# A change to a kernel

A Trainium2 kernel in raw Bass. Each change is traced through the code before it is run; then its result is given, and at the end why.

## The inputs

From the reference program:

~~~python
D_MODEL = 1024
BATCH = 1
SEQ = 128
DEPTH = 2
DEC_BATCH = 1
DEC_SEQ = 1024
PAST_LEN = 128
GRID_W = 64
HEAD_DIM = 64
ATT_HEADS = 8
ATT_KV_HEADS = 2
ATT_GROUP = ATT_HEADS // ATT_KV_HEADS
ATT_WIDTH = ATT_HEADS * HEAD_DIM
KV_WIDTH = ATT_KV_HEADS * HEAD_DIM
M_HEADS = 4
M_DIM = 64
M_WIDTH = M_HEADS * M_DIM
G_GROUPS = 4
G_WIDTH = D_MODEL - ATT_WIDTH - M_WIDTH
CHUNK = 128
Q_BLOCK = 128
D_FF = 4 * D_MODEL
ROPE_BASE = 10000.0
EPS = 1e-6
DEEPNORM_ALPHA = (2 * DEPTH) ** 0.25
DEEPNORM_BETA = (8 * DEPTH) ** -0.25
PROJ_SIZES = (ATT_WIDTH, KV_WIDTH, KV_WIDTH, M_WIDTH, M_WIDTH, M_WIDTH, M_WIDTH, 4 * M_HEADS, G_WIDTH, G_WIDTH)
PROJ_WIDTH = ATT_WIDTH + 2 * KV_WIDTH + 4 * M_WIDTH + 4 * M_HEADS + 2 * G_WIDTH
kernel_name = "hybrid_diffusion_prefix_step"
_drawn_inputs = setup_inputs
def setup_inputs(seed: int = 0) -> dict:
    key = jax.random.key(seed)
    ks = jax.random.split(key, 32)
    nrm = lambda k, shape, s: jax.random.normal(k, shape, jnp.float32) * s
    D = D_MODEL
    gate_off = jnp.array([0.0, 3.0, 0.0, 3.0], jnp.float32)[None, :, None]
    return {
        "x_prompt": nrm(ks[0], (BATCH, SEQ, D), 1.0),
        "x_sample": nrm(ks[1], (DEC_BATCH, DEC_SEQ, D), 1.0),
        "c": nrm(ks[2], (DEC_BATCH, D), 1.0),
        "cache_attn_k": nrm(ks[3], (DEC_BATCH, DEPTH, PAST_LEN, ATT_KV_HEADS, HEAD_DIM), 1.0),
        "cache_attn_v": nrm(ks[4], (DEC_BATCH, DEPTH, PAST_LEN, ATT_KV_HEADS, HEAD_DIM), 1.0),
        "state_mlstm_C": nrm(ks[5], (DEC_BATCH, DEPTH, 2, M_HEADS, M_DIM, M_DIM), 0.1),
        "state_mlstm_n": nrm(ks[6], (DEC_BATCH, DEPTH, 2, M_HEADS, M_DIM), 0.1),
        "state_mlstm_m": nrm(ks[7], (DEC_BATCH, DEPTH, 2, M_HEADS), 0.5),
        "c_ctx": nrm(ks[8], (D,), 1.0),
        "w_mod": nrm(ks[9], (DEPTH, D, 6 * D), 0.5 * D ** -0.5),
        "b_mod": nrm(ks[10], (DEPTH, 6 * D), 0.1),
        "w_in": nrm(ks[11], (DEPTH, D, PROJ_WIDTH), D ** -0.5),
        "q_norm_g": 1.0 + nrm(ks[12], (DEPTH, HEAD_DIM), 0.1),
        "k_norm_g": 1.0 + nrm(ks[13], (DEPTH, HEAD_DIM), 0.1),
        "mlstm_gate_b": gate_off + nrm(ks[14], (DEPTH, 4, M_HEADS), 0.3),
        "gmlp_ln_g": 1.0 + nrm(ks[15], (DEPTH, G_WIDTH), 0.1),
        "gmlp_ln_b": nrm(ks[16], (DEPTH, G_WIDTH), 0.02),
        "gmlp_ws": nrm(ks[17], (DEPTH, G_GROUPS, CHUNK, CHUNK), CHUNK ** -0.5),
        "gmlp_bs": 1.0 + nrm(ks[18], (DEPTH, G_GROUPS, CHUNK), 0.1),
        "w_out": nrm(ks[19], (DEPTH, D, D), DEEPNORM_BETA * D ** -0.5),
        "ln1_g": 1.0 + nrm(ks[20], (DEPTH, D), 0.1),
        "ln1_b": nrm(ks[21], (DEPTH, D), 0.02),
        "w_ff1": nrm(ks[22], (DEPTH, D, D_FF), D ** -0.5),
        "w_ff2": nrm(ks[23], (DEPTH, D_FF, D), DEEPNORM_BETA * D_FF ** -0.5),
        "ln2_g": 1.0 + nrm(ks[24], (DEPTH, D), 0.1),
        "ln2_b": nrm(ks[25], (DEPTH, D), 0.02),
    }
def setup_inputs(seed=0):
    import zlib
    import numpy as np
    out = dict(_drawn_inputs(seed))
    spreads = {}
    factors = {'cache_attn_k': 8.0,
     'cache_attn_v': 8.0,
     'state_mlstm_C': 8.0,
     'state_mlstm_n': 8.0,
     'state_mlstm_m': 8.0,
     'q_norm_g': 8.0,
     'gmlp_ln_g': 3.964,
     'gmlp_ln_b': 8.0,
     'gmlp_bs': 4.636}
    for name, (base, spread) in spreads.items():
        noise = np.random.default_rng([zlib.crc32(name.encode()), seed]).standard_normal(out[name].shape)
        drawn = base * np.exp(spread * noise) if base else spread * noise
        out[name] = jnp.asarray(drawn.astype(out[name].dtype))
    for name, factor in factors.items():
        out[name] = (out[name] * factor).astype(out[name].dtype)
    return out
~~~

## The kernel

This version passes the check below. Parts that the changes do not touch are left out, as marked.

~~~python
from contextlib import ExitStack
import numpy as np
import concourse.bass as bass
from concourse import mybir
ALU = mybir.AluOpType
ACT = mybir.ActivationFunctionType
AX = mybir.AxisListType
F32 = mybir.dt.float32
F32R = mybir.dt.float32r
P = 128
D = 1024
KT = D // P
SEQ = 128
DEC_SEQ = 1024
NS = DEC_SEQ // P
NT = NS + 1
TOK = NT * P
GRP = 3 * P
# ... lines 19 to 33 left out
ZQ, ZK, ZV = 0, 0, 128
# ... lines 35 to 37 left out
RAW = 4
ROWS = 36
VE = HD + 1
PV = 2 * VE
# ... lines 42 to 48 left out
START = 8
NSLOT = 11
NCH = 4
CHUNKS = NL * 3 * NCH
# ... lines 53 to 55 left out
def ring_order():
    def group(n):
        return [("w", n * SLOTS + j) for j in range(SLOTS)]
    out, m = [], NCH
    def chunks(n):
# ... lines 61 to 63 left out
        return [("m", c * KT + k) for c in range(m - n, m) for k in range(KT)]
# ... lines 65 to 73 left out
AT = {e: i for i, e in enumerate(RING)}
C_ID, C_MF, C_MB, C_BM, C_SEL, C_SELP = 0, 128, 256, 384, 514, 514 + 8 * 128
NCONST = C_SELP + 4 * 128
def hidden_blocks():
    out = []
    for m in range(HC // P):
        for ks in (range(KT // 2), range(KT // 2, KT)) if m in (0, 3) else (range(KT),):
            out += [(m, g, ks) for g in range(3)]
    return out
def first_blocks():
    lower, upper = range(KT // 2), range(KT // 2, KT)
    out = [(0, 0, lower), (0, 1, lower), (0, 0, upper), (0, 1, upper), (0, 2, range(KT))]
# ... lines 86 to 117 left out
def build(nc, x_in, cond, w_mod, m_slots, b_mod, w_slots, consts, rope, cache_k, cache_v, state0, row_in,
          qk_g, gln, ws_t, bs_t, ln_gb, y_out, k_out, v_out, c_out, n_out, m_out):
    x1_dram = nc.dram_tensor("x1_dram", (NT, P, D), F32, kind="Internal").ap()
    zq_dram = nc.dram_tensor("zq_dram", (NT, P, W), F32, kind="Internal").ap()
    zk_dram = nc.dram_tensor("zk_dram", (NT, P, W), F32, kind="Internal").ap()
    gate_dram = nc.dram_tensor("gate_dram", (NL, 2, 2, D), F32, kind="Internal").ap()
    with ExitStack() as ctx:
# ... lines 125 to 128 left out
        a_m = a_a + 2 * KT * TOK * 4
# ... lines 130 to 144 left out
        hf = put("hf", [3, D])
        modw = put("modw", [2, KT, W])
# ... lines 147 to 154 left out
        hf2 = put("hf2", [2, D])
# ... lines 156 to 174 left out
        hi = put("hi", [KT, TOK], F32R)
        lo = put("lo", [KT, TOK], F32R)
# ... lines 177 to 236 left out
        sc = put("sc", [KT, 2])
        sce = put("sce", [KT, 2])
        condt = put("condt", [KT, 2])
# ... lines 240 to 264 left out
        modb0 = put("modb0", [NCH, P])
# ... lines 266 to 268 left out
        ps = ctx.enter_context(nc.psum_tensor("ps", [P, 8, 512], F32))
        def sem(name):
            return ctx.enter_context(nc.semaphore(name))
        names = """passed const_ld mk_done mod_b_ld mod_b0_ld mod_st mod_ready silu_e mod_ps mod_row mod_tp mod_col phase_end
            w_hi_done w_lo_done w_used
            xT_ps hf_done hi_done h_done row_ld
# ... lines 275 to 283 left out
        S = dict((n, sem(n)) for n in names)
# ... lines 285 to 289 left out
        X_BANKS = ((3, 4), (5, 7))
# ... lines 291 to 328 left out
        def ff_chunks(l, i):
            if l:
                return []
            return [m for m in range(3 * NCH + FF_CHUNKS * i, 3 * NCH + FF_CHUNKS * (i + 1)) if m < CHUNKS]
        def stored(l):
            return 16 * 4 * NCH * (l + 1)
        def kind_of(m):
            return m // NCH % 3
        def split_hi(act, L, g, prev, js=range(SLOTS)):
# ... lines 338 to 344 left out
        def split_lo(dve, L, g, js=range(SLOTS)):
            for j in js:
                dve.wait_ge(S["w_hi_done"], slot(L, g, j) + 1)
                dve.tensor_tensor(w_lo[:, j, :], w_raw[:, j % RAW, :], w_hi[:, j, :].bitcast(F32),
                                  ALU.subtract).then_inc(S["w_lo_done"], 1)
        def col(L, which, kind, kt, g):
            c = which * 32 + (kind * 2 + kt // 4) * 8 + g * 4 + kt % 4
            return modc[:, c:c + 1]
# ... lines 353 to 356 left out
        def _(sp):
# ... lines 358 to 362 left out
            for n in range(2):
                sp.wait_ge(S["mod_ps"], KT * (n + 1))
                sp.dma_start(modw[:, n], w_mod[2 + n]).then_inc(mod_w_ld[n], 16)
            for j in range(3):
                sp.dma_start(acc[:, 3 * j:3 * j + 3], x_in[3 * j:3 * j + 3].rearrange("t p d -> p t d")).then_inc(x_ld[j], 16)
            for i, (kind, n) in enumerate(RING):
                if i >= RAW:
                    before, k = RING[i - RAW]
                    sp.wait_ge(S["w_lo_done" if before == "w" else "mod_ps"], k + 1)
                src = w_slots[n] if kind == "w" else m_slots[n - NCH * KT]
                sp.dma_start(w_raw[:, i % RAW, :], src).then_inc(w_ld[i % RAW], 16)
        @block.gpsimd
        def _(pool):
            pool.memset(half[:], -0.5)
            pool.sem_inc(S["h_done"], START)
            pool.sem_inc(S["sum_done"], START)
            pool.dma_start(modb0[:], b_mod[0:NCH].rearrange("c p f -> p c f")).then_inc(S["mod_b0_ld"], 16)
            pool.wait_ge(S["mk_done"], 1)
            pool.memset(ones[:], 1.0)
            def bias_of(m):
                if m > NCH:
                    pool.wait_ge(S["mod_row"], m)
                pool.dma_start(modb[:], b_mod[m]).then_inc(S["mod_b_ld"], 16)
            def gates_out(m):
                l, c = m // (3 * NCH), m % NCH
                pool.wait_ge(S["mod_row"], m + 1)
                own(pool)
                for j in range(4):
                    o = (j % 2) * W + c * P
                    pool.dma_start(gate_dram[l, j // 2, :, o:o + P], modr[32 * j:32 * j + 2, :]).then_inc(S["mod_st"], 16)
            def rstd(L, k, ap, n):
                pool.wait_ge(S["pow_in"], 3 * L + k + 1)
                return pool.tensor_tensor(ap, ap, half[:, 0:NT * n].rearrange("p (a b) -> p a b", b=n), ALU.pow)
            def deviation(n, t):
                r = rs[:, t:t + 1]
                pool.wait_ge(S["ln_sq"], n + 1)
# ... lines 399 to 412 stand in the diff
                pool.memset(qbd[:], 0.0).then_inc(S["ml_zero"], 1)
                pool.memset(vext[:], 1.0).then_inc(S["ml_zero"], 1)
                for m in range(NCH, 3 * NCH) if L == 0 else ():
                    bias_of(m)
                    if kind_of(m) == 2:
                        gates_out(m)
                pool.wait_ge(S["row_free"], L + 1)
                own(pool)
                pool.dma_start(cs[:, 0], state0[L]).then_inc(S["cs_ld"], 16)
                pool.memset(cs[:, 9], 0.0).then_inc(S["ml_zero"], 1)
                def spill(s_):
                    pool.wait_ge(S["z_done"], START + 45 * L + 27 + s_ + 1)
                    own(pool)
                    dst = zq_dram if s_ < NT else zk_dram
                    pool.dma_start(dst[s_ % NT], stg[:, s_ % 2]).then_inc(S["sp_out1" if s_ % 2 else "sp_out0"], 16)
                for s_ in range(2 * NT):
                    spill(s_)
                pool.wait_ge(S["z_ps"], START + 45 * (L + 1))
                own(pool)
                pool.dma_start(wst[:], ws_t[L]).then_inc(S["gm_ld"], 16)
                pool.dma_start(bst[:], bs_t[L]).then_inc(S["gm_ld"], 16)
                pool.dma_start(glnb[:], gln[L]).then_inc(S["gm_ld"], 16)
                pool.wait_ge(S["sp_out0"], 16 * NT * (L + 1))
                pool.wait_ge(S["sp_out1"], 16 * NT * (L + 1))
                pool.dma_start(vn[:], zk_dram[:, :, 2 * P:W].rearrange("t p d -> p t d")).then_inc(S["gm_ld"], 16)
                pool.dma_start(kvz[:], zk_dram[:, :, 0:2 * P].rearrange("t p d -> p t d")).then_inc(S["zk_ld"], 16)
                pool.wait_ge(S["cs_ready"], L + 1)
                own(pool)
                for d in range(2):
                    for h in range(MH):
                        part = slice((h % 2) * HD, (h % 2) * HD + HD)
                        pool.dma_start(c_out[L, d, h], cs[part, 10, d, h // 2, 0:HD]).then_inc(S["st_out"], 16)
                        pool.dma_start(n_out[L, d, h], cs[part, 10, d, h // 2, HD:VE]).then_inc(S["st_out"], 16)
                    pool.dma_start(m_out[L, d], mrow[32 * d:32 * d + MH, 3, NS:NT]).then_inc(S["st_out"], 16)
# ... lines 447 to 482 left out
                def step(t, g, nk, pk, nn, prep):
                    G, E, B, A = counts(L, t, g)
                    def added(k):
                        pool.wait_ge(S["ex_done"], START + E + k + 1)
                        pool.wait_ge(S["sum_done"], START + A + k - 1) if k > 1 else pool.wait_ge(S["pv_done"], START + B - PASSES)
                        pool.tensor_tensor(psm[:, g], psm[:, g] if k > 1 else pr[:, 0], pr[:, k], ALU.add).then_inc(S["sum_done"], 1)
# ... lines 489 to 513 left out
                pool.wait_ge(S["xT_ps"], 2 * NT * (L + 1))
                own(pool)
                pool.memset(acc[:], 0.0).then_inc(S["acc_zero"], 1)
                for m in range(3 * NCH, CHUNKS) if L == 0 else ():
# ... lines 518 to 544 left out
        def _(act):
# ... lines 546 to 548 left out
            act.activation(sce[:], condt[:], ACT.Exp, scale=-1.0).then_inc(S["silu_e"], 1)
            act.copy(idr[:], ident[:])
            act.copy(mkr[:], maskt[:]).then_inc(S["mk_done"], 1)
            def hi_of(t, src, count):
                act.wait_ge(S["hf_done"], START + count + 1)
                act.copy(hi[:, :, bass.ds(t * P, P)], src.rearrange("p (k c) -> p k c", c=P)).then_inc(S["hi_done"], 1)
            def squares(n, t, x, out):
                act.wait_ge(S["ln_mu"], n + 1)
                act.drain()
                act.activation(out, x, ACT.Square, bias=nmean[:, t:t + 1], accum_out=rs[:, t:t + 1]).then_inc(S["ln_sq"], 1)
            def modulated(L, t):
                n, u = 2 * NT * L + NT + t, t % 2
                act.wait_ge(S["xT_ps"], n + 1)
                act.wait_ge(S["h_done"], START + n - 1)
                for kt in range(KT // 2, KT):
                    act.activation(hf2[:, u, kt * P:(kt + 1) * P], ps[:, X_BANKS[u][1], (kt % 4) * P:(kt % 4 + 1) * P], ACT.Identity,
                                   bias=col(L, 1, 0, kt, int(t < NS)), scale=col(L, 1, 1, kt, int(t < NS)))
                act.drain()
                hi_of(t, hf2[:, u], n)
            def z_tile(L, c, t, dst, src):
                act.wait_ge(S["z_ps"], START + 45 * L + 9 * c + t + 1)
                act.copy(dst, src).then_inc(S["z_done"], 1)
            def values_m(L, n, done):
                act.copy(vexts[n % 2][:, :, 0:HD], z[:, n, ZVM:ZVM + 256].rearrange("p (h e) -> p h e", e=HD)).then_inc(S[done], 1)
            def states_v(L, n):
                act.wait_ge(S["z_done"], START + 45 * L + 18 + n + 1)
                act.wait_ge(S["u_ps"], START + NT * L + n - 1)
                if n == 0:
                    act.wait_ge(S["ml_zero"], 3 * L + 2)
                if n == 1:
                    act.wait_ge(S["row_free"], L + 1)
                    act.copy(vext2[:, :, HD:VE], ones[:, 0:MH].unsqueeze(2))
                values_m(L, n, "u_v")
            def weights(L, n, d):
                N = NT * L + n
                if d == 0:
                    act.wait_ge(S["u_ps"], START + NT * (L + 1))
                    act.wait_ge(S["m_num"], START + N - 1)
                    values_m(L, n, "m_st")
                else:
                    act.wait_ge(S["m_fin"], START + N - 1)
                    act.activation(ogs[n % 2][:], z[:, n, ZOM:ZOM + 256], ACT.Exp, scale=-1.0).then_inc(S["m_og"], 1)
                act.wait_ge(S["m_D"], START + 2 * N + d + 1)
                for h in range(MH):
                    ins = act.activation(wts[n % 2][:, d, h], ps[:, 3, h * P:(h + 1) * P], ACT.Exp,
# ... lines 594 to 601 stand in the diff
                act.wait_ge(S["row_ld"], 16 * L + 16)
                for g in range(3):
                    act.wait_ge(S["g_ps"], 3 * L + g + 1)
                    act.activation(ri[:, g * GRP:(g + 1) * GRP], ps[0:ROWS, 4 + g, 0:GRP], ACT.Identity, bias=rcon[:, 0:1])
                    ins = act.activation(rf[:, g * GRP:(g + 1) * GRP], ps[64:64 + ROWS, 4 + g, 0:GRP], ACT.Identity, bias=rcon[:, 1:2])
                ins.then_inc(S["gr_done"], 1)
                def turn(c):
                    split_hi(act, L, c + 1, (S["z_ps"], START + 45 * L + 9 * c + 9))
                for t in range(NT):
                    if t == NT - 1:
                        turn(0)
                    z_tile(L, 0, t, z[:, t, ZUG:ZUG + 256], ps[:, t % 2, 0:256])
                act.wait_ge(S["abs_row"], L + 1)
                act.activation(r_b[:], r_b[:], ACT.Exp, scale=-1.0)
                act.drain()
                act.activation(r_b[:], r_b[:], ACT.Ln, bias=1.0).then_inc(S["act_row"], 1)
                for t in range(NT):
                    if t == NT - 1:
                        turn(1)
                    z_tile(L, 1, t, z[:, t, 0:W], ps[:, (1 + t) % 2, :])
                    if t == 4:
                        act.wait_ge(S["dve_row"], L + 1)
                        act.activation(rf[:], rf[:], ACT.Exp)
                        act.activation(r_r[:], r_r[:], ACT.Exp)
                    if t == 5:
                        act.activation(r_d[:], r_d[:], ACT.Exp, scale=-1.0)
                        act.activation(mrow[:, 4], mrow[:, 4], ACT.Exp).then_inc(S["act_row"], 1)
                for t in range(NT):
                    if t == NT - 1:
                        turn(2)
                    z_tile(L, 2, t, z[:, t, W:2 * W], ps[:, t % 2, :])
                    states_v(L, t)
                for s_ in range(2 * NT):
# ... lines 635 to 644 left out
                for t in range(NT):
                    act.activation(vn[:, t], vn[:, t], ACT.Identity, bias=nbias[:, t:t + 1],
                                   scale=rs[:, t:t + 1]).then_inc(S["gm_x"], 1)
# ... lines 648 to 650 left out
                for v in range(HKV):
# ... lines 652 to 654 left out
                    ins = act.copy(vst[:, v, 9, 0:HD], kvz[:, NS, ZV + c:ZV + c + HD])
                ins.then_inc(S["v_st"], 1)
                with act.Fori(0, 5) as i:
                    for u in range(2):
                        n = 10 * L + 2 * i + u
                        k2 = bass.ds((2 * i + u) * P, P)
# ... lines 661 to 701 left out
                for t in range(NT):
                    act.wait_ge(S["yT_ps"], NT * L + t + 1)
                    for k in range(2):
                        ins = act.copy(hi[:, 4 * k:4 * k + 4, t * P:(t + 1) * P],
                                       ps[:, X_BANKS[t % 2][k], :].rearrange("p (a b) -> p a b", b=P))
                    ins.then_inc(S["y_hi"], 1)
# ... lines 708 to 744 left out
        def _(dve):
            dve.memset(modr[:], 0.0)
            for n in ("hf_done", "u_done", "m_qk", "m_sw", "m_fin", "gm_vn", "k_lo",
# ... lines 748 to 750 left out
            dve.tensor_scalar(sce[:], sce[:], 1.0, None, ALU.add)
            dve.drain()
            dve.reciprocal(sce[:], sce[:])
            dve.drain()
            dve.tensor_tensor(sc[:], sce[:], condt[:], ALU.mult).then_inc(S["mod_ready"], 1)
            def mod_rows(m, bank):
                dve.wait_ge(S["mod_ps"], KT * (m + 1))
                if m < NCH:
                    dve.wait_ge(S["mod_b0_ld"], 16)
                else:
                    dve.wait_ge(S["mod_b_ld"], 16 * (m - NCH + 1))
                if m:
                    before = [n for n in range(m) if kind_of(n) < 2]
                    dve.wait_ge(S["mod_tp"], len(before))
                    if kind_of(m - 1) == 2:
                        dve.wait_ge(S["mod_st"], 64 * (m - len(before)))
                own(dve)
                b = modb0[:, m] if m < NCH else modb
                for j in range(4):
                    r = slice(32 * j, 32 * j + 2)
                    ins = dve.tensor_tensor(modr[r, :], ps[r, bank, m % NCH * P:(m % NCH + 1) * P], b[r, :], ALU.add)
                ins.then_inc(S["mod_row"], 1)
            def mod_columns(m, bank):
                k, c = kind_of(m), m % NCH
                dve.wait_ge(S["mod_tp"], len([n for n in range(m + 1) if kind_of(n) < 2]))
                for j in range(4):
                    o = 32 * k + 8 * j + c
                    src = ps[:, bank, 32 * j:32 * j + 2]
                    if j < 2:
                        ins = dve.tensor_copy(modc[:, o:o + 5:4], src)
                    else:
                        ins = dve.tensor_scalar(modc[:, o:o + 5:4], src, 1.0, None, ALU.add)
                ins.then_inc(S["mod_col"], 1)
# ... lines 784 to 797 stand in the diff
                dve.drain()
                dve.tensor_scalar(nmean[:, t:t + 1], a, b, -1.0 / D, ALU.add, ALU.mult).then_inc(S["ln_mu"], 1)
            def normal(n, t, x, weights, done):
                dve.wait_ge(S["ln_sq"], n + 1)
                dve.scalar_tensor_tensor(x, x, nmean[:, t:t + 1], w_row(weights, 0), ALU.add, ALU.mult)
                dve.drain()
                dve.wait_ge(S["ln_rstd"], n + 1)
                dve.scalar_tensor_tensor(x, x, rs[:, t:t + 1], w_row(weights, 1), ALU.mult, ALU.add).then_inc(done, 1)
            def modulate2(L, t):
                n, u = 2 * NT * L + NT + t, t % 2
                dve.wait_ge(S["xT_ps"], n + 1)
                dve.wait_ge(S["h_done"], START + n - 1)
                for kt in range(KT // 2):
                    ins = dve.tensor_scalar(hf2[:, u, kt * P:(kt + 1) * P], ps[:, X_BANKS[u][0], kt * P:(kt + 1) * P],
                                            col(L, 1, 1, kt, int(t < NS)), col(L, 1, 0, kt, int(t < NS)), ALU.mult, ALU.add)
                ins.then_inc(S["hf_done"], 1)
# ... lines 814 to 822 stand in the diff
                        mod_rows(NCH + i, 3)
                        if kind_of(NCH + i) < 2:
                            mod_columns(NCH + i, 2)
                for part in range(3):
                    modulation(0, part)
                split_lo(dve, L, 1)
                dve.wait_ge(S["gr_done"], L + 1)
                dve.scalar_tensor_tensor(r_b[:], rf[:], -1.0, rf[:], ALU.mult, ALU.max).then_inc(S["abs_row"], 1)
                dve.memset(r_r[:], 1.0)
                dve.memset(r_d[:], 0.0)
                dve.memset(r_m[:], 0.0)
                dve.memset(mrow[:], 0.0)
                dve.drain()
                dve.memset(r_r[:, 0:TOK:P], 0.0)
                dve.wait_ge(S["act_row"], 2 * L + 1)
                dve.scalar_tensor_tensor(rf[:], rf[:], 0.0, r_b[:], ALU.min, ALU.subtract)
                dve.drain()
                F, Bk = slice(0, MH), slice(32, 32 + MH)
                dve.tensor_tensor_scan(r_b[F], r_r[F], rf[F], 0.0, ALU.mult, ALU.add)
                dve.tensor_tensor_scan(r_b[Bk, ::-1], r_r[Bk], rf[Bk, ::-1], 0.0, ALU.mult, ALU.add)
                dve.drain()
                dve.tensor_copy(r_d[F, P:DEC_SEQ:P], r_b[F, P - 1:DEC_SEQ - P:P])
                dve.tensor_copy(r_d[Bk, P - 1:DEC_SEQ - P:P], r_b[Bk, P:DEC_SEQ:P])
                dve.tensor_tensor(ri[:], ri[:], r_b[:], ALU.subtract)
                dve.drain()
                N = DEC_SEQ
                dve.tensor_tensor_scan(r_m[F, 0:N], r_d[F, 0:N], ri[F, 0:N], rcon[F, 2:3], ALU.add, ALU.max)
                dve.tensor_tensor_scan(r_m[F, N:TOK], r_d[F, N:TOK], ri[F, N:TOK], 0.0, ALU.add, ALU.max)
                dve.tensor_tensor_scan(r_m[Bk, N - 1::-1], r_d[Bk, N - 1::-1], ri[Bk, N - 1::-1], rcon[Bk, 2:3], ALU.add, ALU.max)
                dve.tensor_tensor_scan(r_m[Bk, TOK - 1:N - 1:-1], r_d[Bk, TOK - 1:N - 1:-1], ri[Bk, TOK - 1:N - 1:-1],
                                       0.0, ALU.add, ALU.max)
                dve.drain()
                dve.tensor_copy(mrow[F, 0], r_b[F, P - 1:TOK:P])
                dve.tensor_copy(mrow[Bk, 0], r_b[Bk, 0:TOK:P])
# ... lines 857 to 861 left out
                dve.tensor_tensor(mrow[:, 3], mrow[:, 0], mrow[:, 1], ALU.add)
# ... lines 863 to 866 left out
                dve.tensor_tensor(mrow[:, 4], mrow[:, 2], mrow[:, 1], ALU.subtract)
                v3 = lambda r: r[:].rearrange("p (c t) -> p c t", t=P)
                dve.tensor_tensor(v3(rf), v3(ri), b2(mrow[:, 1], P), ALU.subtract)
                dve.tensor_tensor(v3(r_r), b2(mrow[:, 2], P), v3(r_m), ALU.subtract)
                dve.tensor_tensor(r_d[:], r_b[:], r_m[:], ALU.add).then_inc(S["dve_row"], 1)
# ... lines 872 to 875 left out
                for a in range(3):
                    src = ps[:, 4 + a, 0:12 * ROWS].rearrange("p (b q r) -> p b q r", b=3, r=ROWS)
                    for d in range(2):
                        dve.tensor_copy(cols[:, 3 * a:3 * a + 3, :, d], src[:, :, :, 32 * d:32 * d + MH])
                for p_ in range(2):
                    dve.tensor_copy(dec[:, :, 0, p_], ps[:, 7, p_ * NT:p_ * NT + NS])
                    ins = dve.tensor_copy(dec[:, :, 1, p_], ps[:, 7, (2 + p_) * NT:(2 + p_) * NT + NS][:, ::-1])
                ins.then_inc(S["row_free"], 1)
                dve.drain()
                split_lo(dve, L, 2)
                def keys_w(n):
# ... lines 887 to 889 left out
                    for d in range(2):
                        ins = dve.scalar_tensor_tensor(kws[n % 2][:, d].rearrange("p (h e) -> p h e", e=HD),
                                                       z[:, n, ZKM:ZKM + 256].rearrange("p (h e) -> p h e", e=HD), M_SCALE,
                                                       b2(cols[:, n, 1, d], HD), ALU.mult, ALU.mult)
                    ins.then_inc(S["u_kw"], 1)
                def states(n, s_f, s_b):
                    dve.wait_ge(S["u_ps"], START + NT * L + n + 1)
                    for d, s_ in enumerate((s_f, s_b)):
                        for e in range(2):
                            a = slice(HD * e, HD * e + HD)
                            src = ps[a, 4 + 2 * (n % 2) + d, 0:2 * PV].rearrange("p (a b) -> p a b", b=PV)
                            ins = dve.tensor_copy(cs[a, s_, d], src[:, :, e * VE:(e + 1) * VE])
                    ins.then_inc(S["u_done"], 1)
# ... lines 903 to 918 left out
                for i in range(NS):
                    dve.tensor_tensor(tmp, flat(cs[:, i]), b2(dec[:, i].rearrange("p a b -> p (a b)"), VE), ALU.mult)
                    dve.drain()
                    ins = dve.tensor_tensor(flat(cs[:, i + 1]), flat(cs[:, i + 1]), tmp, ALU.add)
                    dve.drain()
                ins.then_inc(S["cs_ready"], 1)
                def turned(n):
# ... lines 926 to 928 left out
                    for e in range(2):
                        a = slice(HD * e, HD * e + HD)
# ... lines 931 to 933 left out
                def weighted(n):
# ... lines 935 to 938 left out
                    for d in range(2):
                        ins = dve.tensor_tensor(wt_[:, d].rearrange("p a b -> p (a b)"), ps[:, 2, :],
                                                wt_[:, d].rearrange("p a b -> p (a b)"), ALU.mult)
                    ins.then_inc(S["m_sw"], 1)
                    dve.wait_ge(S["m_og"], N + 1)
                    dve.tensor_scalar(og_[:], og_[:], 1.0, None, ALU.add)
                    dve.drain()
                    dve.reciprocal(og_[:], og_[:])
                def outputs_m(n):
# ... lines 948 to 953 left out
                    for d in range(2):
                        dve.tensor_tensor(hn[:, d], hn[:, d], v(4 + d), ALU.add)
# ... lines 956 to 965 left out
                    dve.tensor_tensor(hh[:, 0], hh[:, 0], hh[:, 1], ALU.add)
# ... lines 967 to 987 left out
                dve.tensor_scalar(rs[:], mv[:, :, 1], EPS, None, ALU.add).then_inc(S["pow_in"], 1)
                def normed_v(i):
# ... lines 990 to 993 left out
                    dve.tensor_tensor(v3, v3, spread(glnb[:, 1], 3), ALU.add).then_inc(S["gm_vn"], 1)
                def gated(i):
                    ug = z[:, 3 * i:3 * i + 3, ZUG:ZUG + 256]
                    dve.wait_ge(S["gm_ps"], 3 * L + i + 1)
                    for u in range(3):
                        dve.tensor_tensor(gs[:, u].rearrange("p (a b) -> p a b", b=HD),
                                          ps[:, 3 * (i % 2) + u, 0:256].rearrange("p (a b) -> p a b", b=HD),
                                          b2(bst[:], HD), ALU.add)
# ... lines 1002 to 1018 left out
                dve.tensor_reduce(ss[:, :, HQ:HQ + HKV], sk.rearrange("p (a b c) -> p a b c", b=HKV, c=HD), AX.X, ALU.add)
                dve.drain()
                k3 = ss[:, :, HQ:HQ + HKV]
                dve.tensor_scalar(k3, k3, 1.0 / HD, EPS, ALU.mult, ALU.add).then_inc(S["pow_in"], 1)
                for i in range(3):
# ... lines 1024 to 1026 left out
                    dve.tensor_reduce(ss[:, 3 * i:3 * i + 3, 0:HQ], sq[:].rearrange("p a (b c) -> p a b c", c=HD), AX.X, ALU.add)
                    dve.drain()
                q3 = ss[:, :, 0:HQ]
                dve.tensor_scalar(q3, q3, 1.0 / HD, EPS, ALU.mult, ALU.add).then_inc(S["pow_in"], 1)
# ... lines 1031 to 1033 left out
                def normed(t, nh, c0, k0, which, extra):
# ... lines 1035 to 1038 left out
                    dve.scalar_tensor_tensor(o_, o_, extra, spread(gq[:, which], nh), ALU.mult, ALU.mult)
                    dve.drain()
                def rotated(t, nh, a):
# ... lines 1042 to 1050 left out
                    dve.tensor_tensor(qd[:, a:a + nh, 0], qd[:, a:a + nh, 0], qd[:, a:a + nh, 1], ALU.add)
# ... lines 1052 to 1060 left out
                for v in range(HKV):
                    kv_ = kn4[:, 0:NS, v]
                    dve.tensor_tensor(kd[:, 0:NS, v, 0], kv_, rp[:, :, 0], ALU.mult)
                    for r in range(2):
                        h_ = slice(r * HD // 2, (r + 1) * HD // 2)
# ... lines 1066 to 1069 left out
                for v in range(HKV):
                    dve.tensor_tensor(kd[:, 0:NS, v, 0], kd[:, 0:NS, v, 0], kd[:, 0:NS, v, 1], ALU.add)
                for tile, src in ((NS, kvt[:, 0]), (NT, kn[:, NS])):
                    dve.tensor_copy(kd[:, tile], src.rearrange("p (a b) -> p a b", b=HD).unsqueeze(2)
                                    .broadcast_to([P, HKV, 2, HD]))
                dve.drain()
                for v in range(HKV):
                    ins = dve.tensor_copy(kd[:, 0:NS, v, 1], kd[:, 0:NS, v, 0])
                ins.then_inc(S["kd_done"], 1)
                with dve.Fori(0, 5) as i:
                    for u in range(2):
                        n = 2 * i + u
                        dve.wait_ge(S["k_hi"], 10 * L + n + 1)
                        dve.tensor_copy(kst2[0:HD, :, bass.ds(n * P, P)], kst[0:HD, :, bass.ds(n * P, P)])
                        dve.tensor_tensor(kst[HD:P, :, bass.ds(n * P, P)], ps[HD:P, u, 0:2 * P].rearrange("p (a b) -> p a b", b=P),
                                          q_hi[HD:P, u, 0:2].bitcast(F32), ALU.subtract).then_inc(S["k_lo"], 1)
# ... lines 1086 to 1095 left out
                def queries_lo(G, g):
                    dve.wait_ge(S["q_hi_done"], G + 1)
                    dve.tensor_tensor(q_lo[0:HD, g], ps[0:HD, 7, :].rearrange("p (a b) -> p a b", b=P),
                                      q_hi[0:HD, g].bitcast(F32), ALU.subtract).then_inc(S["q_lo_done"], 1)
# ... lines 1100 to 1103 left out
                def outputs(t, g, G, nk):
# ... lines 1105 to 1108 left out
                    if nk > 1:
                        dve.tensor_reduce(rinv[:], s4, AX.X, ALU.add)
# ... lines 1111 to 1114 left out
                        dve.tensor_tensor(o3, o3, o4[:, :, 0:HD], ALU.add)
# ... lines 1116 to 1134 left out
                for g in range(2):
                    queries(0, g)
                queries_lo(NG * L, 0)
                for h in range(HG):
                    maximum(NG * L, 0, h, NT)
                walk(dve, L, step)
                outputs(NS, 1, NG * (L + 1) - 1, 1)
                phase(dve, L, 4)
                def y_low(t):
                    dve.wait_ge(S["y_hi"], NT * L + t + 1)
                    for k in range(2):
                        r = (slice(None), slice(4 * k, 4 * k + 4), slice(t * P, (t + 1) * P))
                        ins = dve.tensor_tensor(lo[r], ps[:, X_BANKS[t % 2][k], :].rearrange("p (a b) -> p a b", b=P),
                                                hi[r].bitcast(F32), ALU.subtract)
                    ins.then_inc(S["y_lo"], 1)
                def residual(n, t):
                    k = 18 * L + 9 * n + t
                    g = int(t < NS)
                    dve.wait_ge(S["o_out"], START + k + 1)
                    dve.tensor_tensor(lnt[:, (n + t) % 2], ps[:, t % 3, :], gate[:, g, n * W:(n + 1) * W], ALU.mult)
                    dve.drain()
                    r = x_half(t, n)
                    dve.scalar_tensor_tensor(r, r, ALPHA, lnt[:, (n + t) % 2], ALU.mult, ALU.add,
                                             accum_out=mv[:, t, n:n + 1]).then_inc(S["xr_half"], 1)
                y_low(0)
                y_low(1)
                for t in range(NT):
                    if t + 2 < NT:
                        y_low(t + 2)
                    if t == 0:
                        dve.wait_ge(S["xa_ld"], 16 * 5 * (L + 1))
                    if t == NT - 1:
                        split_lo(dve, L, 6)
# ... lines 1168 to 1177 stand in the diff
                    residual(1, t)
                    negated_mean(t, mv[:, t, 0:1], mv[:, t, 1:2])
                    if t == NT - 1:
                        split_lo(dve, L, 7, range(RAW))
                    if t:
                        normal1(t - 1)
                    if t >= 5:
                        low2(t - 5)
                    if t >= 4:
                        modulate2(L, t - 4)
                low2(4)
                modulate2(L, 5)
                normal1(NT - 1)
                low2(5)
                modulate2(L, 6)
                split_lo(dve, L, 7, range(RAW, SLOTS))
                for t in range(7, NT):
                    modulate2(L, t)
                    low2(t - 1)
                low2(NT - 1)
                def hidden(i, b):
                    n = 12 * (NFF * L + i) + b
                    dve.wait_ge(S["r_done"], START + n + 1)
                    dve.tensor_tensor(fsq[:, b % 2], fr[:, b % 2], fr[:, b % 2], ALU.mult)
                    dve.drain()
                    r = (slice(None), slice((b % 3) * GRP, (b % 3 + 1) * GRP))
                    dve.wait_ge(S["fhi_done"], n + 1)
                    dve.tensor_tensor(f_lo[b // 3][r], fsq[:, b % 2], f_hi[b // 3][r].bitcast(F32), ALU.subtract).then_inc(S["flo_done"], 1)
                def summed(i, s_, by_halves):
                    n = 18 * (NFF * L + i) + s_
                    t, h_ = output_blocks(by_halves)[s_]
                    dve.wait_ge(S["f_ps"], START + n + 1)
                    a = acc[:, t, h_ * W:(h_ + 1) * W]
                    dve.tensor_tensor(a, a, ps[:, 3 + s_ % 3, :], ALU.add).then_inc(S["f_acc"], 1)
# ... lines 1212 to 1240 left out
                for t in range(NT + 1):
                    if t < NT:
# ... lines 1243 to 1251 left out
                        dve.scalar_tensor_tensor(a, x1t[:, t], ALPHA, a, ALU.mult, ALU.add, accum_out=mv[:, t, 0:1])
# ... lines 1253 to 1259 left out
        def _(pe):
# ... lines 1261 to 1266 left out
            def mod_slots(m, ks, bank):
                c = m % NCH
                if m and ks[0] == 0:
                    pe.wait_ge(S["mod_row"], m)
                for k in ks:
                    if m < NCH:
                        src = modw[:, m % 2, k]
                        pe.wait_ge(mod_w_ld[m % 2], 16 * (m // 2 + 1))
                    else:
                        n = m * KT + k
                        src = w_raw[:, AT["m", n] % RAW]
                        pe.wait_ge(w_ld[AT["m", n] % RAW], landed("m", n))
                    for j in range(4):
                        mm = pe.matmul(ps[32 * j:32 * j + 2, bank, c * P:(c + 1) * P], sc[:, k, :], src[:, j * P:(j + 1) * P],
                                       start=(k == 0), stop=(k == KT - 1))
                    mm.then_inc(S["mod_ps"], 1)
            def mod_turn(m, bank):
                pe.wait_ge(S["mod_row"], m + 1)
                before = len([n for n in range(m) if kind_of(n) < 2])
                if before:
                    pe.wait_ge(S["mod_col"], before)
                pe.transpose(ps[:, bank, 0:98], modr[0:98, :], ident[0:98, 0:98]).then_inc(S["mod_tp"], 1)
            for m in range(NCH):
                mod_slots(m, range(KT), 6)
                mod_turn(m, 7)
            def product(out, a_hi, a_lo, b_hi, b_lo, first, last, used=None):
                mm = pe.matmul(out, a_hi, b_hi, start=first, stop=False)
                if used is not None:
                    mm.then_inc(used, 1)
                pe.matmul(out, a_hi, b_lo, start=False, stop=False)
                return pe.matmul(out, a_lo, b_hi, start=False, stop=last)
            def dense(L, g, t, bank, cols_, wait_w, last_tile, done):
                out = ps[:, bank, 0:cols_]
                a = slice(t * P, (t + 1) * P)
                for k in range(KT):
                    if wait_w:
                        pe.wait_ge(S["w_lo_done"], slot(L, g, k) + 1)
                    mm = product(out, hi[:, k, a], lo[:, k, a], w_hi[:, k, 0:cols_], w_lo[:, k, 0:cols_],
                                 k == 0, k == KT - 1, S["w_used"] if last_tile and k else None)
                mm.then_inc(done, 1)
            for L in range(NL):
# ... lines 1308 to 1314 stand in the diff
                phase(pe, L, 0)
                for g in range(3):
                    a = slice(g * GRP, (g + 1) * GRP)
                    for k in range(KT):
                        if g == 0:
                            pe.wait_ge(S["w_lo_done"], slot(L, 0, k) + 1)
                        mm = product(ps[:, 4 + g, 0:GRP], w_hi[:, k, 256:384], w_lo[:, k, 256:384], hi[:, k, a], lo[:, k, a],
                                     k == 0, k == KT - 1)
                    mm.then_inc(S["g_ps"], 1)
                def modulation(c, t):
                    here = Z_CHUNKS.get(c, ()) if L == 0 else ()
                    if not here or t == 0:
                        return
                    n, w_ = (2, 4) if len(here) == 3 else (3, 3)
                    i, at = (t - 1) // n, (t - 1) % n * w_
                    if i < len(here):
                        mod_slots(NCH + here[i], range(at, min(at + w_, KT)), 3)
                    if 0 < i <= len(here) and at == 0 and kind_of(NCH + here[i - 1]) < 2:
                        mod_turn(NCH + here[i - 1], 2)
                def rows_T():
                    pe.wait_ge(S["act_row"], 2 * L + 2)
                    own(pe)
                    for t in range(NT):
                        for q, r in enumerate((ri, rf, r_r, r_d)):
                            o = (t % 3) * 4 * ROWS + q * ROWS
                            pe.transpose(ps[:, 4 + t // 3, o:o + ROWS], r[:, t * P:(t + 1) * P], ident[0:ROWS, 0:ROWS])
                    pe.wait_ge(S["ml_ld"], 32 * L + 32)
                    for j in range(4):
                        mm = pe.matmul(ps[:, 7, j * NT:(j + 1) * NT], selp[0:ROWS, j], mrow[:, 4], start=True, stop=True)
                    mm.then_inc(S["rt_ps"], 1)
                def states(n):
                    pe.wait_ge(S["u_v"], NT * L + n + 1)
                    pe.wait_ge(S["u_kw"], NT * L + n + 1)
                    pe.wait_ge(S["u_done"], START + NT * L + n - 1)
# ... lines 1349 to 1439 left out
                def scores_T(G, E, g, j, nk, pk):
# ... lines 1441 to 1444 left out
                    k2 = slice((j if nk == NT else NT) * P, (j + 1 if nk == NT else NT + 1) * P)
# ... lines 1446 to 1523 left out
                def y_turned(t):
                    pe.wait_ge(S["y_lo"], START + NT * L + t - 1)
                    for k in range(KT):
# ... lines 1527 to 1529 left out
                def x_turned(t):
                    pe.wait_ge(S["xr_done"], NT * L + t + 1)
                    pe.wait_ge(S["hi_done"], 2 * NT * L + NT + t - 1)
                    for k in range(KT):
                        mm = pe.transpose(ps[:, X_BANKS[t % 2][k // 4], (k % 4) * P:(k % 4 + 1) * P], x_half(t, k // 4)[:, (k % 4) * P:(k % 4 + 1) * P], ident[:])
                    mm.then_inc(S["xT_ps"], 1)
# ... lines 1536 to 1548 left out
                def modulation(i, part, k):
                    for m in ff_chunks(L, i)[part:part + 1]:
                        if k in range(KT):
                            mod_slots(m, range(k, k + 1), 6)
                        if k == KT + 1 and kind_of(m) < 2:
                            mod_turn(m, 7)
                def first_product(i):
                    for m, g, ks in hidden_blocks() if i else first_blocks():
                        b = 3 * m + g
                        if not i and not m and not ks[0]:
                            x_turned(6 + g)
                            pe.wait_ge(S["h_done"], START + 2 * NT * L + NT + 3 * g + 3)
                        n = 12 * (NFF * L + i) + b
                        a = slice(g * GRP, (g + 1) * GRP)
                        if ks[0] == 0:
                            pe.wait_ge(S["r_done"], START + n - 2)
                        for k in ks:
                            if b == 0:
                                pe.wait_ge(S["w_lo_done"], slot(L, 2 * i + 7, k) + 1)
                            freed = b == 11 and k not in (0, KT // 2) or b == 9 and k == KT // 2
                            mm = product(ps[:, g, 0:GRP], w_hi[:, k, m * P:(m + 1) * P], w_lo[:, k, m * P:(m + 1) * P],
                                         hi[:, k, a], lo[:, k, a], k == 0, k == KT - 1, S["w_used"] if freed else None)
                        if ks[-1] < KT - 1:
# ... lines 1572 to 1574 left out
                def second_product(i, by_halves):
                    order = output_blocks(by_halves)
                    for s_, (t, hf_) in enumerate(order):
                        n = 18 * (NFF * L + i) + s_
                        a = slice(t * P, (t + 1) * P)
# ... lines 1580 to 1600 left out
def layout(x_prompt, x_sample, c, cache_attn_k, cache_attn_v, state_mlstm_C, state_mlstm_n, state_mlstm_m,
# ... lines 1602 to 1607 left out
    out["cond"] = np.stack([a["c_ctx"].reshape(KT, P), a["c"].reshape(KT, P)], -1).transpose(1, 0, 2)
    wm = a["w_mod"].reshape(NL, KT, P, 12, NCH, P)[:, :, :, np.array(HALVES)].transpose(0, 3, 5, 1, 2, 4, 6)
    wm = wm.reshape(CHUNKS, KT, P, W)
    out["w_mod"] = wm[0:NCH].transpose(0, 2, 1, 3)
    out["m_slots"] = wm[NCH:].reshape((CHUNKS - NCH) * KT, P, W)
    bm = a["b_mod"].reshape(NL, 12, NCH, P)[:, np.array(HALVES)].transpose(0, 1, 3, 2, 4).reshape(CHUNKS, 4, P)
# ... lines 1614 to 1623 left out
    for l in range(NL):
        groups = [first[l], np.concatenate([qm[l], km[l]], -1), np.concatenate([vm[l], om[l]], -1), qa[l],
                  np.concatenate([ka[l], va[l], vg[l]], -1), a["w_out"][l][:, :W], a["w_out"][l][:, W:]]
        groups = [g.reshape(KT, P, W) for g in groups]
        for i in range(NFF):
            groups.append(a["w_ff1"][l][:, i * HC:(i + 1) * HC].reshape(KT, P, W))
# ... lines 1630 to 1675 left out
~~~

## The check

Each version is built for the chip and then run in the instruction-level simulator with its race detector on. The run must end, and the outputs must be finite and agree with the reference within bounds. A version can fail by a data race, a semaphore race, a deadlock, NaN or inf, wrong values, a read of memory that it has not written, or a refusal by the build. The simulator fills memory that was never written with NaN and refuses most reads of bytes that still belong to an earlier tile.

## Change 1, to the kernel above

~~~diff
--- before.py
+++ after.py
@@ -399,14 +399,8 @@
                 pool.tensor_scalar(r, r, 1.0 / D, EPS, ALU.mult, ALU.add)
                 pool.drain()
                 pool.tensor_tensor(r, r, half[:, 0:1], ALU.pow).then_inc(S["ln_rstd"], 1)
-            def lo_of(t, src, count):
-                pool.wait_ge(S["hi_done"], count + 1)
-                pool.tensor_tensor(lo[:, :, bass.ds(t * P, P)], src.rearrange("p (k c) -> p k c", c=P),
-                                   hi[:, :, bass.ds(t * P, P)].bitcast(F32), ALU.subtract).then_inc(S["h_done"], 1)
             for L in range(NL):
                 pool.dma_start(rcon[:], row_in[L]).then_inc(S["row_ld"], 16)
-                for t in range(NT):
-                    lo_of(t, hf[:, t % 3], 2 * NT * L + t)
                 phase(pool, L, 0)
                 pool.dma_start(selc[:], consts[:, C_SEL:C_SEL + 8 * P].rearrange("p (a b) -> p a b", b=P)).then_inc(S["ml_ld"], 16)
                 pool.dma_start(selp[:], consts[:, C_SELP:C_SELP + 4 * P].rearrange("p (a b) -> p a b", b=P)).then_inc(S["ml_ld"], 16)
@@ -594,8 +588,17 @@
                                          bias=cols[:, n, 0, d, h:h + 1])
                 ins.then_inc(S["m_w"], 1)
             for L in range(NL):
+                if L == 0:
+                    act.wait_ge(S["mod_col"], NCH)
                 for t in range(NT):
-                    hi_of(t, hf[:, t % 3], 2 * NT * L + t)
+                    n, u = 2 * NT * L + t, t % 3
+                    act.wait_ge(S["xT_ps"], n + 1)
+                    act.wait_ge(S["h_done"], START + n - 2)
+                    for kt in range(KT // 2, KT):
+                        act.activation(hf[:, u, kt * P:(kt + 1) * P], ps[:, 2 * u + 1, (kt % 4) * P:(kt % 4 + 1) * P], ACT.Identity,
+                                       bias=col(L, 0, 0, kt, int(t < NS)), scale=col(L, 0, 1, kt, int(t < NS)))
+                    act.drain()
+                    hi_of(t, hf[:, u], n)
                     if not L and t in (5, NT - 1):
                         split_hi(act, 0, 0, None, range(RAW) if t == 5 else range(RAW, SLOTS))
                 phase(act, L, 0)
@@ -784,14 +787,19 @@
             for m in range(NCH):
                 mod_rows(m, 6)
                 mod_columns(m, 7)
-            def modulate(L, n, which, dst, u, g):
-                dve.wait_ge(S["xT_ps"], 2 * NT * L + n + 1)
-                dve.wait_ge(S["h_done"], START + 2 * NT * L + n - 2)
-                for kt in range(KT):
-                    ins = dve.tensor_scalar(dst[:, u, kt * P:(kt + 1) * P],
-                                            ps[:, 2 * u + kt // 4, (kt % 4) * P:(kt % 4 + 1) * P],
-                                            col(L, which, 1, kt, g), col(L, which, 0, kt, g), ALU.mult, ALU.add)
+            def modulate1(L, t):
+                n, u = 2 * NT * L + t, t % 3
+                dve.wait_ge(S["xT_ps"], n + 1)
+                dve.wait_ge(S["h_done"], START + n - 2)
+                for kt in range(KT // 2):
+                    ins = dve.tensor_scalar(hf[:, u, kt * P:(kt + 1) * P], ps[:, 2 * u, kt * P:(kt + 1) * P],
+                                            col(L, 0, 1, kt, int(t < NS)), col(L, 0, 0, kt, int(t < NS)), ALU.mult, ALU.add)
                 ins.then_inc(S["hf_done"], 1)
+            def low(n, t, src):
+                c = slice(t * P, (t + 1) * P)
+                dve.wait_ge(S["hi_done"], n + 1)
+                dve.tensor_tensor(lo[:, :, c], src.rearrange("p (k c) -> p k c", c=P),
+                                  hi[:, :, c].bitcast(F32), ALU.subtract).then_inc(S["h_done"], 1)
             def b2(ap, n):
                 return ap.unsqueeze(len(ap.shape)).broadcast_to([*ap.shape, n])
             def negated_mean(t, a, b):
@@ -814,9 +822,12 @@
             for L in range(NL):
                 dve.drain()
                 for t in range(NT):
-                    modulate(L, t, 0, hf, t % 3, int(t < NS))
+                    modulate1(L, t)
+                    if t:
+                        low(2 * NT * L + t - 1, t - 1, hf[:, (t - 1) % 3])
                     if not L and t in (5, NT - 1):
                         split_lo(dve, 0, 0, range(RAW) if t == 5 else range(RAW, SLOTS))
+                low(2 * NT * L + NS, NS, hf[:, NS % 3])
                 phase(dve, L, 0)
                 def modulation(c, part):
                     for i in Z_CHUNKS.get(c, ())[part:part + 1] if L == 0 else ():
@@ -1168,10 +1179,7 @@
                     residual(0, t)
                 dve.wait_ge(S["xb_ld"], 16 * 3 * (L + 1))
                 def low2(t):
-                    c = slice(t * P, (t + 1) * P)
-                    dve.wait_ge(S["hi_done"], 2 * NT * L + NT + t + 1)
-                    dve.tensor_tensor(lo[:, :, c], hf2[:, t % 2].rearrange("p (k c) -> p k c", c=P),
-                                      hi[:, :, c].bitcast(F32), ALU.subtract).then_inc(S["h_done"], 1)
+                    low(2 * NT * L + NT + t, t, hf2[:, t % 2])
                 def normal1(t):
                     normal(2 * NT * L + t, t, x_row(t), lnb, S["xr_done"])
                 for t in range(NT):
@@ -1308,7 +1316,8 @@
                 for t in range(NT):
                     if t % 3 == 0:
                         pe.wait_ge(x_ld[t // 3], 16)
-                    pe.wait_ge(S["hf_done"], START + 2 * NT * L + t - 2)
+                    if L or t > 2:
+                        pe.wait_ge(S["hi_done"], 2 * NT * L + t - 2)
                     for k in range(KT):
                         mm = pe.transpose(ps[:, 2 * (t % 3) + k // 4, (k % 4) * P:(k % 4 + 1) * P], acc[:, t, k * P:(k + 1) * P], ident[:])
                     mm.then_inc(S["xT_ps"], 1)
~~~

### Trace

1. Hunks in order.
 - Pool: `lo_of` and its nine calls per layer go. With them go the Pool waits on `hi_done`, the Pool increments of `h_done`, and the Pool writes to `lo`.
 - ACT: a wait `mod_col >= NCH` for layer 0. Per tile there are waits on `xT_ps` and `h_done`, four activations from bank 2u+1 into columns 512..1023 of `hf[:, u]`, a drain, then `hi_of`.
 - DVE helpers: `modulate` becomes `modulate1` (bank 2u, columns 0..511 of `hf`). `low` is new and writes `lo` and increments `h_done`.
 - DVE loop: `modulate1(t)`, then `low` of tile t-1, and a final `low` of tile 8.
 - DVE `low2` calls `low` with the same numbers.
 - PE: the `hf_done` wait becomes `hi_done >= 18L + t - 2`, skipped for L=0, t<=2.

2. Coverage of `hf`. DVE has kt 0..3, reading `ps[:, 2*u, kt*P:...]`. ACT has kt 4..7, reading `ps[:, 2*u+1, (kt%4)*P:...]`. PE writes `ps[:, 2*(t%3)+k//4, (k%4)*P:...]`, so k=4..7 land in bank 2u+1 at offsets 0..384. All eight blocks are covered once. DVE takes scale then shift under mult, add. ACT computes func(scale*in+bias) with scale kind 1 and bias kind 0. The values agree.

3. Are the modulation columns ready for ACT in layer 0? `col` with which=0 uses columns (kind*2+kt//4)*8 + g*4 + kt%4. `mod_columns(m)` for m=0..3 has k=0 and writes `modc[:, o:o+5:4]` with o = 8j+c, so j = kind*2+kt//4 and both g. The +1 for j>=2 falls on kind 1. Each call increments `mod_col` once, on its last instruction, so 4 means all four chunks. The next increment comes from z-stage chunks behind phase 0, and only DVE increments it. DVE itself has `dve.drain()` between `mod_columns` and its first read.

4. Can that wait block? `mod_col` needs PE `mod_turn`, DVE `mod_ready`, and the ACT `silu_e`, issued earlier on ACT. Pool loads `modb0` before its own wait on `mk_done`. There is no cycle.

5. Starting value of `h_done`. Pool does `sem_inc(S["h_done"], START)` first, START=8. Tile 0 on DVE and ACT waits for 8+0-2 = 6. The first DVE increment is `low(0)`, which needs `hi_done >= 1`, which comes after ACT passed `h_done >= 6`. DVE therefore cannot increment before the Pool increment. Could Pool and DVE increments swap under a wait? For t<=2 the thresholds are 6, 7, 8, met by Pool alone; for t=3 the threshold is 9, met only by `low(0)`.

6. First trips, L=0. PE transposes tiles 0, 1, 2 into banks 0/1, 2/3, 4/5 with only `x_ld` waits; the mod work used banks 6 and 7. DVE: `modulate1(0)` gives `hf_done`=9. ACT fills the upper half, drains, sees 9, copies and sets `hi_done`=1. DVE: `modulate1(1)`, then `low(0)` sets `h_done`=9. `modulate1(2)`, `low(1)` gives 10. PE tile 3 needs `hi_done >= 1`. `modulate1(3)` needs `xT_ps >= 4` and `h_done >= 9`. All are produced by earlier instructions.

7. Middle trip t=5. DVE: `modulate1(5)` (h_done>=11, from `low(2)`), `low(4)`, then `split_lo` on slots 0..3, which waits for ACT `split_hi`, issued after `hi` of tile 5. ACT tile 5 needs `h_done >= 11` and `hf_done >= 14`, both already issued by DVE before `split_lo`. `low(5)` comes only after `split_lo`; does ACT need it first? It needs 14 = START+6 at t=8, and DVE issues `low(5)` at t=6, before its second split. No loop.

8. Last trip t=8. DVE: `modulate1(8)`, `low(7)`, `split_lo` on 4..7. ACT reaches its split after `hi(8)`, which needs `hf_done >= 17` and `h_done >= 14`. SP refills the raw slots on `w_lo_done` from slots 0..3, split at t=5. PE tile 8 needs `hi_done >= 6`. Then `low(2NT*L+NS, NS, hf[:, 2])` gives `h_done`=17, which is START+9. `low2(0)` gives START+10, and `first_product` g=0 waits for START+12, after three such tiles, as the counting requires.

9. Reuse of `hf[:, u]`. Both writers of tile t wait for `h_done >= START+n-2`, meaning `low` of n-3 finished; that low followed `hi_done`, so the ACT copy of n-3 finished too. `low` reads both halves: the ACT half is behind `act.drain()` and `hi_done`, and the DVE half is behind `hf_done`, which ACT awaited before `hi_done`. The DVE DRAIN alone does not make a same-engine read-after-write safe, as the Trainium skill's VectorE page says; here the read has this semaphore round trip.

10. PSUM reuse. PE tile t overwrites banks last read by tile t-3, after `hi_done >= t-2`. That hi follows the ACT activations (drained) and `hf_done` from DVE. The old `hf_done` wait would have missed the ACT reads of bank 2u+1; the new wait includes both. The PSUM page of the Trainium skill makes a same-bank, same-quadrant access by two engines a collision: DVE reads bank 2u while ACT reads bank 2u+1, and PE is in a different pair, so none shares a bank.

11. After the loop, the gate products write banks 4..6 and read `lo`. ACT's last bank 5 read, DVE's last `low`, and Pool's absence all stand before each engine's `phase(..., L, 0)`. The body of `phase` is left out; `low` of tile 8 precedes `phase(dve, L, 0)`, where the Pool lo used to precede Pool's. Pool now arrives early, and its `selc`/`selp` loads still follow the phase.

12. Layer 1. Counts: `xT_ps >= 19`, `h_done >= START+16`, `hi_done >= 16` at t=0; layer 0 leaves 18 of each, so they match. PE reads `acc` tiles 0..2 with thresholds that old layer-0 counts already meet, both before and after the change, so the ordering on the final norm must sit in the left-out lines 1580 to 1600 or similar. ACT's read of columns 0..31 for chunks 12..15 has no `mod_col` wait; it hangs on `xT_ps >= 19`, hence on PE having awaited DVE's final norm, which DVE issues after the feed-forward modulation. The aliasing of `hf` with late layer-0 buffers is in left-out lines; ACT now writes there with the same `xT_ps` wait but without DVE's own program order. This stays a residual risk, with no printed line showing a fault.

13. PE for t=3 of layer 1: `hi_done >= 19` requires ACT tile 0, which requires `modulate1` of layer 1, so DVE is past all its layer-0 norms, as with the former `hf_done` wait.

14. Operand legality. ACT reads fp32 PSUM and writes SBUF with [P,1] fp32 bias and scale, the same form as `modulated`. `low` has two SBUF inputs, both starting at partition 0, and the same dtypes as the former `low2`. Name check: `low` is defined before the loop and uses no per-layer name, and `hi_of` is defined above.

15. Weighing: no deadlock, count mismatch or bank sharing was found. The riskiest new access is the ACT write and PSUM read of the upper half. It is closed by the `h_done` wait for `hf` and by PE's `hi_done >= 2*NT*L + t - 2` for the banks. The remaining doubt is the layer boundary. The forecast is that the version passes.

Verdict before the run: it passes the check (chance of passing: 86 in 100).

### Result

The version passed the check. It also gave the right result on a Trainium2 chip.

## Why change 1 passed

A near version failed with a data race:

~~~text
RaceCondition: Single-core race (core 0)
READ(modc_124) without proper synchronization with prior op WRITE(modc_124) which is DVE instruction #34, but this READ is only synchronized with DVE instructions through #32.
Prior Instruction I-6289 : DVE TensorCopy out=[dt.float32@modc_124_set+11:[[64, 128], [4, 2]]] in=[dt.float32@ps_set+3616:[[4096, 128], [1, 2]]] 
Current Instruction I-2283 : ACT Activation out=[dt.float32@hf_53_set+896:[[3072, 128], [1, 128]]] in=[dt.float32@ps_set+896:[[4096, 128], [1, 128]], dt.float32@modc_124_set+15:[[64, 128], [1, 1]], dt.float32@modc_124_set+31:[[64, 128], [1, 1]], 0] func=ActivationFunctionType.Identity 
~~~

From that version to this one:

~~~diff
--- before.py
+++ after.py
@@ -589,4 +589,6 @@
                 ins.then_inc(S["m_w"], 1)
             for L in range(NL):
+                if L == 0:
+                    act.wait_ge(S["mod_col"], NCH)
                 for t in range(NT):
                     n, u = 2 * NT * L + t, t % 3
~~~

The change moves half of each layer's first modulation to ACT. There ACT now reads `modc`, as it already did in `modulated`, and in the printed lines only DVE writes `modc`. `modulate1` stays on DVE, behind its own `mod_columns` and `dve.drain()`. ACT has no such program order, so `if L == 0: act.wait_ge(S["mod_col"], NCH)` must supply it.

The near version lacks exactly those two lines. Its message pairs a DVE TensorCopy writing columns 11 and 15 (`modc` +11, step 4, count 2) with an ACT Activation reading bias column 15 and scale column 31 into `hf` +896. From the code, that write is `mod_columns(3)` with j=1 (8+3), and the read is tile 0, kt=7, g=1.

The wait on `xT_ps` does not help. Before its first x transpose, PE has waited in `mod_turn(3)` for `mod_row` >= 4 and `mod_col` >= 3, but not for the fourth column increment. That matches "only synchronized with DVE instructions through #32"; #32 is likely the last row add of `mod_rows(3)`. `hf_done` is awaited only in `hi_of`, after the four activations. `mod_col` >= 4 comes from the last column write of chunk 3, so it orders all four chunks. The deciding rule, that a cross-engine read needs a wait reaching its producer, comes from the message and the code.

The trace in hindsight. The forecast was right. Step 3 decided it: it asks whether the columns are ready for ACT and derives from `mod_columns` that a count of 4 covers all chunks. The near run confirms that this wait is needed. 

Step 15 names the `hf` and bank reuse as the riskiest access, although the failure seen next door was on `modc`; steps 9 and 10 close the reuse correctly.

Steps 11 and 12 rest on left-out lines: the body of `phase`, the aliasing of `hf`, and the end of layer 0 behind the missing layer-1 `mod_col` wait. The passing simulator run, with its race detector on, settles those doubts for the checker. The chip run shows only a right result.

To carry over. When part of a computation moves to another engine, list every operand it reads, the per-partition bias and scale included, and check that a wait on the new engine reaches the last write of each. A wait that arrives through a third engine covers, of the producer's writes, only those that the third engine's own waits had reached, directly or through other engines.
